# A change to a kernel

A Trainium2 kernel in Tile. Each change is traced through the code before it is run; then its result is given, and at the end why.

## The reference

~~~python
import numpy as np
def setup_inputs():
    batch, heads, seq, dim = 8, 8, 512, 64
    return {
        "q": np.random.randn(batch, heads, seq, dim).astype(np.float32),
        "k": np.random.randn(batch, heads, seq, dim).astype(np.float32),
    }
def reference(q: np.ndarray, k: np.ndarray) -> np.ndarray:
    scale = 1.0 / np.sqrt(q.shape[-1])
    return (np.einsum('bhqd,bhkd->bhqk', q, k) * scale).astype(np.float32)
import numpy as _np_drawn
_drawn = setup_inputs
def setup_inputs():
    _np_drawn.random.seed(56809997)
    return _drawn()
~~~

## The kernel

This version passes the check below.

~~~python
import concourse.bass as bass
import concourse.tile as tile
from concourse import bass_utils, mybir
def kernel_body(
    tc: tile.TileContext,
    q: bass.AP,
    k: bass.AP,
    out: bass.AP,
):
    nc = tc.nc
    B, H, S, D = q.shape
    scale = 1.0 / (D ** 0.5)
    P = 128
    Q = 32
    UNITS = B // 2
    G = H // 2
    M = P // (2 * H)
    R = S // M
    J = R // 2
    RO = 8
    JJ = J // RO
    W = 4
    ALL = 2 * B
    SETS = 2 * UNITS
    SLOTS = UNITS - 1
    f32 = mybir.dt.float32
    bf16 = mybir.dt.bfloat16
    names = ["ready", "zeroed", "turned", "pe", "out", "act0", "act1", "set0", "set1"]
    sem = {name: nc.alloc_semaphore(name) for name in names}
    load_sems = [nc.alloc_semaphore(f"load{n}") for n in range(2 * UNITS)]
    halves = [load_sems[0], nc.alloc_semaphore("load0b")]
    store_sems = [nc.alloc_semaphore(f"store{n}") for n in range(UNITS)]
    q_r = q.rearrange("(v b) (x s h) (m j) d -> v (s h m) (b x) (j d)", b=2, x=2, s=2, j=R)
    k_r = k.rearrange("(v b) (x s h) (m j) d -> v (s h m) (b x) (j d)", b=2, x=2, s=2, j=R)
    k_0 = k.rearrange("(v b) (x s h) (m j) d -> v b (s h m) x (j d)", b=2, x=2, s=2, m=Q)[0]
    out_r = out.rearrange("(v b) (x s h) (u i) k -> v s b (h u) x (i k)", b=2, x=2, s=2, i=RO)
    bigs = [nc.alloc_sbuf_tensor(f"big{n}", [P, 2, RO, S], f32)[:] for n in range(UNITS)]
    xb = nc.alloc_sbuf_tensor("xb", [P, 2 * SLOTS, J, D, 2], bf16)[:]
    kT = nc.alloc_sbuf_tensor("kT", [P, 2 * G, S], bf16)[:]
    qz = nc.alloc_sbuf_tensor("qz", [P, 2 * G, RO, P], bf16)[:]
    ps = nc.alloc_psum_tensor("ps", [P, RO, S], f32)[:]
    xw = xb.rearrange("p n w d e -> p n (w d e)").bitcast(f32).rearrange(
        "p n (w d) -> p n w d", d=D)
    kw = kT.bitcast(f32)
    qw = qz.bitcast(f32)
    def xf(v):
        return bigs[v].rearrange("p x i k -> p (x i k)").rearrange("p (x s c) -> p x s c", x=2, s=2)
    def slot(v, x):
        return v % SLOTS * 2 + x
    for s, queue in enumerate((nc.sync, nc.scalar)):
        first_load = queue.dma_start(
            out=xf(0)[:, 0, s].rearrange("p (x c) -> p x c", x=2), in_=k_0[s]
        ).then_inc(halves[s], 16)
        tc.no_tile_sem_insts.add(first_load.ins.name)
    tc.close()
    tc.compile()
    for n in range(1, 2 * UNITS):
        v, x = divmod(n, 2)
        nc.sync.dma_start(out=xf(v)[:, x].rearrange("p s c -> p (s c)"), in_=(k_r, q_r)[x][v]
                          ).then_inc(load_sems[n], 16)
    for g in range(ALL):
        if g < ALL - 1:
            nc.sync.wait_ge(sem["pe"], 4 * g + 6)
        else:
            nc.sync.wait_ge(sem["out"], 1)
        nc.sync.dma_start(out=out_r[g // 4, g // 2 % 2, g % 2],
                          in_=bigs[g % UNITS].rearrange("p x i k -> p x (i k)")
                          ).then_inc(store_sems[g % UNITS], 16)
    for n in range(UNITS):
        nc.sync.wait_ge(store_sems[n], 16)
    for v in range(UNITS):
        if v == SLOTS:
            nc.gpsimd.wait_ge(sem["turned"], 1)
            nc.gpsimd.sem_inc(sem["set1"], 1)
        for x in range(2):
            if v or x:
                nc.gpsimd.wait_ge(load_sems[2 * v + x], 16)
            for s in range(2):
                if v == x == 0:
                    nc.gpsimd.wait_ge(halves[s], 16)
                src = xf(v)[:, x, s]
                dst = xb[:, slot(v, x)]
                if x == 0:
                    src = src.rearrange("p (w e d) -> p w e d", e=2, d=D)
                    dst = dst[:, s * J // 2:(s + 1) * J // 2].rearrange("p w d e -> p w e d")
                else:
                    src = src.rearrange("p (jj e i d) -> p jj e i d", e=2, i=RO, d=D)
                    dst = dst.rearrange("p (i jj) d e -> p jj e i d", i=RO)[
                        :, s * JJ // 2:(s + 1) * JJ // 2]
                cast = nc.gpsimd.tensor_copy(out=dst, in_=src)
            cast.then_inc(sem["ready"], 1)
        nc.gpsimd.wait_ge(sem["ready"], 2 * v + 2)
        nc.gpsimd.sem_inc(store_sems[v], 16)
    pe = nc.tensor
    pe.wait_ge(sem["set0"], 1)
    with pe.Fori(0, ALL // 4):
        for t in range(4):
            two, r = divmod(t, 2)
            was = (t + 3) % 4
            waits = {(0, 0): (f"act{was // 2}", was % 2 * 4 + 3), (0, 1): (f"store{t}", 16),
                     (0, W): (f"act{was // 2}", was % 2 * 4 + 4),
                     (1, 0): (f"act{two}", 4 * r + 1), (1, W): (f"act{two}", 4 * r + 2)}
            takes = {(1, 1): (f"store{t}", 16)}
            if r == 0:
                takes |= {(0, 5): (f"act{1 - two}", 8), (1, 2): (f"set{two}", 1)}
            else:
                waits[1, 6] = (f"set{1 - two}", 1)
            every = sem | {f"store{n}": store_sems[n] for n in range(UNITS)}
            for x in range(2):
                for i in range(RO):
                    if (x, i) in waits:
                        name, count = waits[x, i]
                        pe.wait_ge(every[name], count)
                    ins = pe.matmul(out=ps[:, i], lhsT=qz[:, 2 * t + x, i], rhs=kT[:, 2 * t + x],
                                    start=True, stop=True)
                    if i % W == W - 1:
                        ins.then_inc(sem["pe"], 1)
                    elif (x, i) in takes:
                        name, count = takes[x, i]
                        ins.then_inc(every[name], -count)
    for g in range(ALL):
        for n in range(4):
            x, i = n // 2, n % 2 * W
            nc.scalar.wait_ge(sem["pe"], 4 * g + n + 1)
            freed = nc.scalar.mul(out=bigs[g % UNITS][:, x, i:i + W], in_=ps[:, i:i + W], mul=scale)
            freed.then_inc(sem["out" if (g, n) == (ALL - 1, 3) else f"act{g // 2 % 2}"], 1)
    def turn_keys(b, y, heads=slice(0, G)):
        s = b % 2 * 2 * Q
        out = kw[2 * y * Q:2 * (y + 1) * Q, b % 2 * G:(b % 2 + 1) * G]
        src = xw[s:s + 2 * Q, slot(b // 2, 0), :, y * Q:(y + 1) * Q]
        if b < 2:
            out = out[:, heads].rearrange("d g (m w) -> d g w m", m=Q)
            src = src.rearrange("p (g w) d -> p g w d", g=G)[:, heads]
        else:
            out = out.rearrange("d g (m w) -> d w m g", w=J)
        return nc.vector.transpose(out=out, in_=src)
    def turn_queries(b, y, h, rows=slice(0, RO)):
        s = (b % 2 * 2 + h) * Q
        d = (2 * y + h) * Q
        return nc.vector.transpose(
            out=qw[d:d + Q, b % 2 * G:(b % 2 + 1) * G, rows, h * Q:(h + 1) * Q].rearrange(
                "d g i (m jj) -> d i jj m g", jj=JJ),
            in_=xw[s:s + Q, slot(b // 2, 1), :, y * Q:(y + 1) * Q].rearrange(
                "p (i jj) d -> p i jj d", i=RO)[:, rows])
    sides = [(y, h) for y in range(2) for h in range(2)]
    nc.vector.memset(qz, 0.0).then_inc(sem["zeroed"], 1)
    nc.vector.wait_ge(sem["zeroed"], 1)
    nc.vector.wait_ge(sem["ready"], 1)
    for n in range(2):
        for y in range(2):
            last = turn_keys(0, y, slice(2 * n, 2 * n + 2))
    last.then_inc(sem["act1"], 7)
    nc.vector.wait_ge(sem["ready"], 2)
    for n in range(RO // W):
        for y, h in sides:
            last = turn_queries(0, y, h, slice(n * W, (n + 1) * W))
        last.then_inc(sem[("set0", "act1")[n]], 1)
    for b in range(1, SETS):
        if b >= 2:
            nc.vector.wait_ge(sem["pe"], 8 * (b - 1))
        if b % 2 == 0:
            nc.vector.wait_ge(sem["ready"], b + 1)
        for y in range(2):
            turn_keys(b, y)
        if b % 2 == 0:
            nc.vector.wait_ge(sem["ready"], b + 2)
        for y, h in sides:
            last = turn_queries(b, y, h)
        last.then_inc(sem["turned" if b == 1 else f"set{b % 2}"], 1)
    nc.vector.sem_inc(sem["set0"], 1)
_INS = ['q', 'k']
_OUTS = [((8, 8, 512, 512), 'float32')]
def kernel(**inputs):
    import numpy as _np
    import concourse.bacc as _bacc
    import concourse.tile as _tile
    from concourse import mybir as _mybir
    from concourse.bass_utils import run_bass_kernel_spmd as _run
    nc = _bacc.Bacc("TRN2", target_bir_lowering=False, num_devices=1)
    arrays, args = {}, []
    for name in _INS:
        a = _np.ascontiguousarray(inputs[name])
        if a.dtype.kind in "iu":
            a = a.astype(_np.int64)
        arrays[f"in_{name}_dram"] = a
        args.append(nc.dram_tensor(f"in_{name}_dram", a.shape, _mybir.dt.from_np(a.dtype), kind="ExternalInput").ap())
    for i, (shape, dtype) in enumerate(_OUTS):
        dt = _mybir.dt.from_np(_np.dtype(dtype))
        args.append(nc.dram_tensor(f"out_{i}_dram", shape, dt, kind="ExternalOutput").ap())
    with _tile.TileContext(nc) as tc:
        kernel_body(tc, *args)
    r = _run(nc, [arrays], core_ids=[0])
    got = tuple(r.results[0][f"out_{i}_dram"] for i in range(len(_OUTS)))
    return got[0]
~~~

## The check

Each version is built for the chip and then run in the instruction-level simulator with its race detector on. The run must end, and the outputs must be finite and agree with the reference within bounds. A version can fail by a data race, a semaphore race, a deadlock, NaN or inf, wrong values, a read of memory that it has not written, or a refusal by the build. The simulator fills memory that was never written with NaN and refuses most reads of bytes that still belong to an earlier tile. Tile gives a tile its slot at its first write; tiles of one tag take their slots in the order in which the code first writes them, while other ready work may be reordered; a deadlock over slots is found when the kernel is built.

## Change 1, to the kernel above

~~~diff
--- before.py
+++ after.py
@@ -25,16 +25,16 @@
     SLOTS = UNITS - 1
     f32 = mybir.dt.float32
     bf16 = mybir.dt.bfloat16
-    names = ["ready", "zeroed", "turned", "pe", "out", "act0", "act1", "set0", "set1"]
+    names = ["ready", "zeroed", "turned", "pe", "out", "bank0", "bank1", "set0", "set1", "free0", "free1"]
     sem = {name: nc.alloc_semaphore(name) for name in names}
     load_sems = [nc.alloc_semaphore(f"load{n}") for n in range(2 * UNITS)]
     halves = [load_sems[0], nc.alloc_semaphore("load0b")]
-    store_sems = [nc.alloc_semaphore(f"store{n}") for n in range(UNITS)]
     q_r = q.rearrange("(v b) (x s h) (m j) d -> v (s h m) (b x) (j d)", b=2, x=2, s=2, j=R)
     k_r = k.rearrange("(v b) (x s h) (m j) d -> v (s h m) (b x) (j d)", b=2, x=2, s=2, j=R)
     k_0 = k.rearrange("(v b) (x s h) (m j) d -> v b (s h m) x (j d)", b=2, x=2, s=2, m=Q)[0]
-    out_r = out.rearrange("(v b) (x s h) (u i) k -> v s b (h u) x (i k)", b=2, x=2, s=2, i=RO)
-    bigs = [nc.alloc_sbuf_tensor(f"big{n}", [P, 2, RO, S], f32)[:] for n in range(UNITS)]
+    out_r = out.rearrange("(v b) (x s h) (u i) k -> v s (h u) (b x) (i k)", b=2, x=2, s=2, i=RO)
+    big = nc.alloc_sbuf_tensor("big", [P, UNITS, 2, RO, S], f32)[:]
+    bigs = [big[:, n] for n in range(UNITS)]
     xb = nc.alloc_sbuf_tensor("xb", [P, 2 * SLOTS, J, D, 2], bf16)[:]
     kT = nc.alloc_sbuf_tensor("kT", [P, 2 * G, S], bf16)[:]
     qz = nc.alloc_sbuf_tensor("qz", [P, 2 * G, RO, P], bf16)[:]
@@ -59,15 +59,24 @@
         nc.sync.dma_start(out=xf(v)[:, x].rearrange("p s c -> p (s c)"), in_=(k_r, q_r)[x][v]
                           ).then_inc(load_sems[n], 16)
     for g in range(ALL):
-        if g < ALL - 1:
+        if g < UNITS - 1:
             nc.sync.wait_ge(sem["pe"], 4 * g + 6)
-        else:
-            nc.sync.wait_ge(sem["out"], 1)
-        nc.sync.dma_start(out=out_r[g // 4, g // 2 % 2, g % 2],
-                          in_=bigs[g % UNITS].rearrange("p x i k -> p x (i k)")
-                          ).then_inc(store_sems[g % UNITS], 16)
-    for n in range(UNITS):
-        nc.sync.wait_ge(store_sems[n], 16)
+        elif g % 2:
+            nc.sync.wait_ge(sem["out"], (g - UNITS + 3) // 2)
+        else:
+            continue
+        dst = out_r[g // 4, g // 2 % 2]
+        free = sem[f"free{g // 2 % 2}"]
+        if g < UNITS:
+            nc.sync.dma_start(out=dst[:, g % 2 * 2:g % 2 * 2 + 2],
+                              in_=bigs[g].rearrange("p x i k -> p x (i k)")).then_inc(free, 16)
+        else:
+            nc.sync.dma_start(out=dst, in_=big[:, g % UNITS - 1:g % UNITS + 1].rearrange(
+                "p n x i k -> p (n x) (i k)")).then_inc(free, 32)
+        if UNITS - 1 <= g < ALL - 1:
+            nc.sync.sem_inc(sem["bank1"], 1)
+    for n in range(2):
+        nc.sync.wait_ge(sem[f"free{n}"], 32)
     for v in range(UNITS):
         if v == SLOTS:
             nc.gpsimd.wait_ge(sem["turned"], 1)
@@ -89,41 +98,49 @@
                         :, s * JJ // 2:(s + 1) * JJ // 2]
                 cast = nc.gpsimd.tensor_copy(out=dst, in_=src)
             cast.then_inc(sem["ready"], 1)
-        nc.gpsimd.wait_ge(sem["ready"], 2 * v + 2)
-        nc.gpsimd.sem_inc(store_sems[v], 16)
+        if v % 2 == 0:
+            nc.gpsimd.wait_ge(sem["ready"], 2 * v + 2)
+            nc.gpsimd.sem_inc(sem[f"free{v // 2}"], 32)
     pe = nc.tensor
     pe.wait_ge(sem["set0"], 1)
     with pe.Fori(0, ALL // 4):
         for t in range(4):
             two, r = divmod(t, 2)
-            was = (t + 3) % 4
-            waits = {(0, 0): (f"act{was // 2}", was % 2 * 4 + 3), (0, 1): (f"store{t}", 16),
-                     (0, W): (f"act{was // 2}", was % 2 * 4 + 4),
-                     (1, 0): (f"act{two}", 4 * r + 1), (1, W): (f"act{two}", 4 * r + 2)}
-            takes = {(1, 1): (f"store{t}", 16)}
+            waits = {(x, i): (f"bank{i // W}", 1) for x in range(2) for i in (0, W)}
+            takes = {(0, 2): ("bank0", 1), (0, 5): ("bank1", 1),
+                     (1, 1): ("bank0", 1), (1, 5): ("bank1", 1)}
             if r == 0:
-                takes |= {(0, 5): (f"act{1 - two}", 8), (1, 2): (f"set{two}", 1)}
+                waits[0, 1] = (f"free{two}", 32)
+                takes |= {(0, 6): (f"free{two}", 32), (1, 2): (f"set{two}", 1)}
             else:
-                waits[1, 6] = (f"set{1 - two}", 1)
-            every = sem | {f"store{n}": store_sems[n] for n in range(UNITS)}
+                waits |= {(0, 1): ("ready", 2 * t + 2), (1, 6): (f"set{1 - two}", 1)}
             for x in range(2):
                 for i in range(RO):
                     if (x, i) in waits:
                         name, count = waits[x, i]
-                        pe.wait_ge(every[name], count)
+                        pe.wait_ge(sem[name], count)
                     ins = pe.matmul(out=ps[:, i], lhsT=qz[:, 2 * t + x, i], rhs=kT[:, 2 * t + x],
                                     start=True, stop=True)
                     if i % W == W - 1:
                         ins.then_inc(sem["pe"], 1)
                     elif (x, i) in takes:
                         name, count = takes[x, i]
-                        ins.then_inc(every[name], -count)
+                        ins.then_inc(sem[name], -count)
+    def evacuate(g, n):
+        x, i = n // 2, n % 2 * W
+        by_vector = g >= UNITS and n == 1
+        engine = nc.vector if by_vector else nc.scalar
+        engine.wait_ge(sem["pe"], 4 * g + n + 1)
+        to, src = bigs[g % UNITS][:, x, i:i + W], ps[:, i:i + W]
+        if by_vector:
+            freed = nc.vector.tensor_scalar_mul(out=to, in0=src, scalar1=scale)
+        else:
+            freed = nc.scalar.mul(out=to, in_=src, mul=scale)
+        freed.then_inc(sem["out" if g >= UNITS - 1 and g % 2 and n == 3 else f"bank{n % 2}"], 1)
     for g in range(ALL):
         for n in range(4):
-            x, i = n // 2, n % 2 * W
-            nc.scalar.wait_ge(sem["pe"], 4 * g + n + 1)
-            freed = nc.scalar.mul(out=bigs[g % UNITS][:, x, i:i + W], in_=ps[:, i:i + W], mul=scale)
-            freed.then_inc(sem["out" if (g, n) == (ALL - 1, 3) else f"act{g // 2 % 2}"], 1)
+            if g < UNITS or n != 1:
+                evacuate(g, n)
     def turn_keys(b, y, heads=slice(0, G)):
         s = b % 2 * 2 * Q
         out = kw[2 * y * Q:2 * (y + 1) * Q, b % 2 * G:(b % 2 + 1) * G]
@@ -149,12 +166,12 @@
     for n in range(2):
         for y in range(2):
             last = turn_keys(0, y, slice(2 * n, 2 * n + 2))
-    last.then_inc(sem["act1"], 7)
+    last.then_inc(sem["bank0"], 1)
     nc.vector.wait_ge(sem["ready"], 2)
     for n in range(RO // W):
         for y, h in sides:
             last = turn_queries(0, y, h, slice(n * W, (n + 1) * W))
-        last.then_inc(sem[("set0", "act1")[n]], 1)
+        last.then_inc(sem[("set0", "bank1")[n]], 1)
     for b in range(1, SETS):
         if b >= 2:
             nc.vector.wait_ge(sem["pe"], 8 * (b - 1))
@@ -162,11 +179,17 @@
             nc.vector.wait_ge(sem["ready"], b + 1)
         for y in range(2):
             turn_keys(b, y)
+        if b > 2:
+            evacuate(2 * b - 2, 1)
         if b % 2 == 0:
             nc.vector.wait_ge(sem["ready"], b + 2)
-        for y, h in sides:
+        for n, (y, h) in enumerate(sides):
+            if b > 2 and n == 2:
+                evacuate(2 * b - 1, 1)
             last = turn_queries(b, y, h)
         last.then_inc(sem["turned" if b == 1 else f"set{b % 2}"], 1)
+    for g in (ALL - 2, ALL - 1):
+        evacuate(g, 1)
     nc.vector.sem_inc(sem["set0"], 1)
 _INS = ['q', 'k']
 _OUTS = [((8, 8, 512, 512), 'float32')]
~~~

### Trace

1. The hunks, in order.
- Semaphores: `act0/1` become `bank0/1`, `free0/1` are added, `store_sems` go. `out_r` merges `(b x)`. The four `bigs` become views of one `big`, same bytes.
- Sync: single stores for g=0..3, paired stores for g=5,7,..,15, increments on `free`, a sequencer increment of `bank1`.
- GpSimd: `free{v//2}` +32 after v=0 and v=2 only.
- PE: waits and takes on `bank`, `free`, `set`, `ready`.
- `evacuate`: n=1 moves to VectorE for g>=4; n=3 of odd g>=3 increments `out`.
- VectorE: new seeds, interleaved evacuations.

2. Constants: UNITS=4, ALL=16, SETS=8, RO=8, W=4. Group g=4·trip+t, step n=2x+i//4; `pe` reaches 4g+n+1 after step n. Steps 0 and 2 write banks 0-3, steps 1 and 3 banks 4-7.

3. `bank0`. Seed 1 from `turn_keys`. Step 0 waits >=1 and takes at (0,2); evacuation n=0 adds 1; step 2 waits at (1,0), takes at (1,1); evacuation n=2 adds 1 for the next group. Can a wait pass on a stale 1 before the take lands? The take at (0,2) is followed by the wait on `bank1` at (0,4), and then by the wait on `bank0` at (1,0). The Trainium skill, "TensorE: Matmul & The Clock Gate", states that matmuls start and end in program order, but a wait in front of a later matmul may be tested while an earlier one is in flight. Distance from take to next wait: (0,2) to (1,0) six matmuls; (1,1) to next (0,0) seven.

4. `bank1`. Take at (0,5), next wait at (1,4): seven matmuls. Take at (1,5), next wait at (0,4): seven. What forces the take to have completed? Between (0,5) and (1,4) stands the wait at (1,0) for `bank0`, given by evacuation n=0, which needs only matmul (0,3) complete. So (1,0) may start once (0,3) is done and ScalarE has finished; (0,5) completing before the test at (1,4) is not proven by a semaphore chain. For `bank0`: between (0,2) and (1,0) stands the wait at (0,4) on `bank1`, given by evacuation n=3 of the previous group, which proves nothing about (0,2). Between (1,1) and next (0,0) stands (1,4), met by evacuation n=1, which proves (0,7) only.

5. Compare the old pattern: take of `act{1-two}` 8 at (0,5) of t=0, next wait on that semaphore at (1,0) of t=2, with chained waits in between that prove completion. The old `store{t}` was retested four groups later. The new code retests after six or seven matmuls with no such proof, resting on the pipeline being shallower than six matmuls. Matmuls stream one after another, each overlapping only the drain of the previous, so in time the take has landed if waits are tested at the head of the engine queue. Whether the detector accepts this distance the Trainium skill does not say. The odd positions (0,2), (1,1) give a suspicion of a semaphore race that stays open.

6. `bank1` counts. Seed 1 from the second `turn_queries` block. n=1 always adds `bank1`. n=3 adds `bank1` except for odd g>=3, where it adds `out`; sync then waits `out` >= (g-1)//2 (g=3: 1, g=5: 2, g=15: 7), issues the store and adds `bank1` for g=3..13. Seven `out` increments match. Sync order: the store of g=2 waits `pe`>=14, reached in group 3 step 1, before `out` 1. The count balances, and g=15 needs no successor.

7. Stores of odd g. `out` comes from ScalarE's n=3. Is VectorE's n=1 of g covered? ScalarE waited `pe`>=4g+4, step 3 waited `bank1` from VectorE's n=1. Covered, and group g-1 lies earlier in the same chain. ScalarE's n=2 of g: same engine, earlier instruction; the old code used the same argument for g=15 only. ScalarE's queue is strict FIFO per the Trainium skill, "PSUM — Partial Sum Buffer", so n=3 completing follows n=2. For g<3, `pe`>=4g+6 means step 1 of g+1, which waited on evacuation n=3 of g.

8. `free0`. GpSimd adds 32 after `ready`>=2. Group 0 waits 32 at (0,1), takes at (0,6). Stores g=0 and g=1 add 16 each; group 4 waits 32, so both have landed. Stores g=5, 9, 13 add 32 each (5//2%2=0); groups 8 and 12 take; the last 32 meets the final wait. Can sync's final `wait_ge(free0, 32)` pass early? It follows the wait `out`>=7, after group 12's take; only the g=13 store remains. `free1`: GpSimd v=2, group 2 takes, stores 2,3, group 6, store 7, group 10, store 11, group 14, store 15. The take at (0,6) of group 14 is proven by `out` 7. A larger multiple of 16 is allowed; the Trainium skill, "DMA: Bandwidth & Descriptors", says the sequencer adds the excess at once, so 32 still needs all engines.

9. Does the wait at (0,1) protect the evacuation? Evacuation n=0 waits for (0,3), after (0,1). For r=1, group 1 waits `ready`>=4, group 3 `ready`>=8, so casts out of `bigs[1]`, `bigs[3]` are done. Later odd groups are covered by the pair's `free`. The store of g=0 increments `free0` after `pe`>=6, after the take at (0,6).

10. Store shapes. g=5: `big[:, 0:2]`, groups 4 and 5, dst `out_r[1,0]` with (b x)=4, n matches b=g%2. g=7: `big[:, 2:4]`, `out_r[1,1]`. Merging `(b x)`: b stride 8 heads, x stride 4 heads, contiguous. Values map as before.

11. VectorE deadlock? At b=3: waits `pe`>=16, turns keys, evacuates g=4 n=1 (`pe`>=18). Group 4 needs set b=2, waited at group 3 (1,6), issued earlier. Then two `turn_queries`, evacuation g=5 n=1 (`pe`>=22): group 5 step 1 needs only evacuation (4,3). Then `set1`, waited at group 5 (1,6). No cycle. b=7 handles 12 and 13, the tail 14 and 15; group 15's wait on `set0` gets the final `sem_inc`. That increment follows VectorE's wait `pe`>=62, after group 12's take. The run ends.

12. Bank conflicts. VectorE reads banks 4-7 while ScalarE reads 0-3 and PE writes 0-3; step 3 waits for VectorE. `tensor_scalar_mul` has one PSUM input and an immediate: legal. Within one group, writes to `big` by the two engines are disjoint slices.

13. Weighing. Counts, shapes and data orders close, provided each take lands before the next wait on that semaphore. The one open point is step 4: `bank0` and `bank1` are decremented on matmul completion and retested six or seven matmuls later with no chain proving completion, a shorter span than any in the passing code. The placement looks sized to the matmul pipeline, and in-order completion favours it. Forecast: a pass is somewhat more likely; the riskiest access is step 2's write to banks 0-3, closed by `pe.wait_ge(sem["bank0"], 1)` at (1,0) after the take at (0,2); a semaphore race is the alternative.

Verdict before the run: it passes the check (chance of passing: 52 in 100).

### Result

The version failed with a semaphore race.

~~~text
SemaphoreRace: PE (I-169) waits for semaphore $105 bank0 >= 1 but is not ordered after PE (I-161) (decremented it to 0), which can make it false again: on hardware the wait may pass before that, after it, or never.
~~~

## Trying a fix

Step 4 found it. The message's I-161 is a take that lowers `bank0` to 0, and I-169 the next `bank0` >= 1 wait. `bank1` has the same gap. One semaphore per evacuation step puts proving waits between each take and retest.

~~~diff
--- before.py
+++ after.py
@@ -26,5 +26,6 @@
     f32 = mybir.dt.float32
     bf16 = mybir.dt.bfloat16
-    names = ["ready", "zeroed", "turned", "pe", "out", "bank0", "bank1", "set0", "set1", "free0", "free1"]
+    names = ["ready", "zeroed", "turned", "pe", "out", "bank0", "bank1", "bank2", "bank3",
+             "set0", "set1", "free0", "free1"]
     sem = {name: nc.alloc_semaphore(name) for name in names}
     load_sems = [nc.alloc_semaphore(f"load{n}") for n in range(2 * UNITS)]
@@ -75,5 +76,5 @@
                 "p n x i k -> p (n x) (i k)")).then_inc(free, 32)
         if UNITS - 1 <= g < ALL - 1:
-            nc.sync.sem_inc(sem["bank1"], 1)
+            nc.sync.sem_inc(sem["bank3"], 1)
     for n in range(2):
         nc.sync.wait_ge(sem[f"free{n}"], 32)
@@ -107,6 +108,6 @@
         for t in range(4):
             two, r = divmod(t, 2)
-            waits = {(x, i): (f"bank{i // W}", 1) for x in range(2) for i in (0, W)}
-            takes = {(0, 2): ("bank0", 1), (0, 5): ("bank1", 1),
+            waits = {(x, i): (f"bank{2 * (1 - x) + i // W}", 1) for x in range(2) for i in (0, W)}
+            takes = {(0, 2): ("bank2", 1), (0, 5): ("bank3", 1),
                      (1, 1): ("bank0", 1), (1, 5): ("bank1", 1)}
             if r == 0:
@@ -137,5 +138,5 @@
         else:
             freed = nc.scalar.mul(out=to, in_=src, mul=scale)
-        freed.then_inc(sem["out" if g >= UNITS - 1 and g % 2 and n == 3 else f"bank{n % 2}"], 1)
+        freed.then_inc(sem["out" if g >= UNITS - 1 and g % 2 and n == 3 else f"bank{n}"], 1)
     for g in range(ALL):
         for n in range(4):
@@ -167,10 +168,10 @@
         for y in range(2):
             last = turn_keys(0, y, slice(2 * n, 2 * n + 2))
-    last.then_inc(sem["bank0"], 1)
+    last.then_inc(sem["bank2"], 1)
     nc.vector.wait_ge(sem["ready"], 2)
     for n in range(RO // W):
         for y, h in sides:
             last = turn_queries(0, y, h, slice(n * W, (n + 1) * W))
-        last.then_inc(sem[("set0", "bank1")[n]], 1)
+        last.then_inc(sem[("set0", "bank3")[n]], 1)
     for b in range(1, SETS):
         if b >= 2:
~~~

Each bank semaphore is now retested four steps after its take. The wait two steps after a take, on another semaphore, needs an evacuation that followed that take's step, so the take is proven. Seeds go to `bank2` and `bank3`, the sync increment to `bank3`, and counts still balance at one per group. The remaining risk is a fault hidden behind the first, such as the increments of 32 on `free`; the recount of `free`, `out` and `set` shows none. Chance of passing: 85 in 100.

The patched version passed the check.

The run confirms that the patched version passes the check; it was not run on a chip. The patch cures the fault: each take and its retest now have other semaphores' waits between them that prove completion, and `bank1`'s gap closes with `bank0`'s. It gives up no overlap and no part of the change, for two more semaphores. No run tested the `bank1` and `bank3` part alone, so the need for it rests on the code.

## Why change 1 failed

The rule that decides is the message's own: a wait must be ordered after the decrement before it when the old value already meets the wait and the decrement can make it false again. The original kernel kept it by retesting a taken `act` semaphore two groups later, behind waits on the other one that could be met only after the take's matmul had completed.

An early pass could let the next step overwrite PSUM banks not yet evacuated. The Trainium skill, "PSUM — Partial Sum Buffer", says that semaphore operations run on the sequencer, which waits only for earlier instructions to be dispatched, not to complete. So the wait may be tested while the take's matmul is still in flight; the failing version was not run on a chip.

The trace in hindsight. Step 4 named the missing order: the wait at (0,4) "proves nothing about (0,2)". Step 5 then softened it: "in time the take has landed if waits are tested at the head of the engine queue". That condition was never checked, and elapsed time is not an order. Step 13 went wrong outright: "The placement looks sized to the matmul pipeline, and in-order completion favours it", calling the access "closed by `pe.wait_ge(sem["bank0"], 1)` at (1,0)". That wait is itself one of the unordered waits. In-order completion orders matmuls among themselves; it does not order a wait after an earlier matmul's completion.

The printed code was enough to find the missing order. The check lists a semaphore race among the failures, though it does not define one; the same threshold 1 stands before and after each take, and the chain is missing from group 0 on. The second gap named in step 4, on `bank1`, is real in the code and absent from the patched version.

To carry over. When an instruction decrements a semaphore on completion and an engine later waits on it at a count that the old value already meets but the lowered value does not, look for an order that holds that wait back until the instruction has completed, such as a wait in between that can only be met after it. A distance of six or seven matmuls is not such an order.
